# Two-block hybrid sequence model with attention, SSM, linear recurrences and Hyena

A Trainium2 kernel in raw Bass, and a series of changes to it. Each change is traced through the code, then its result is given.

The kernel runs two model blocks on one core, with hand-placed semaphores in place of a scheduler. `Gemm.run` streams weights by SP transfers through an eight-slot ring, TensorE sums into four PSUM banks, and an `evacuate` callback empties each bank; `arrived`, `consumed`, `summed` and `drained` order these steps. Each `Sem` counts its increments while the program is traced, and `value` adds `turn * per_turn` inside a `prog.loop`, using per-turn counts from a first build. Every `Sem` is raised by its `unit` on `gpsimd` at creation, which gives the first waits their credit, and `begin()` holds all engines until those increments are done. Mixers outside the matmul ring use `Engine.do`, which by default chains each operation on its engine's `done` semaphore, and `join` brings the four compute engines together between phases.

## The inputs

The reference program's inputs, by name, type and shape:

~~~text
x: float32 [1, 256, 2048]
meta_tokens: float32 [16, 2048]
norm_mix_g: float32 [1, 2048]
w_in: float32 [1, 2048, 2560]
q_norm_g: float32 [1, 64]
k_norm_g: float32 [1, 64]
attn_sinks: float32 [1, 16]
ssm_lambda_re: float32 [1, 64, 64]
ssm_lambda_im: float32 [1, 64, 64]
ssm_log_step: float32 [1, 64]
ssm_b_re: float32 [1, 64, 64, 16]
ssm_b_im: float32 [1, 64, 64, 16]
ssm_c_re: float32 [1, 64, 16, 64]
ssm_c_im: float32 [1, 64, 16, 64]
ssm_d: float32 [1, 1024]
w_glu: float32 [1, 1024, 1024]
b_glu: float32 [1, 1024]
attn_out_g: float32 [1, 1024]
ssm_out_g: float32 [1, 1024]
w_out: float32 [1, 2048, 2048]
norm_mlp_g: float32 [1, 2048]
w_up: float32 [1, 2048, 8192]
w_down: float32 [1, 8192, 2048]
c_2: float32 [1, 2048]
ctx_2: float32 [1, 256, 2048]
c_ctx_2: float32 [2048]
w_ada_2: float32 [1, 2048, 12288]
b_ada_2: float32 [1, 12288]
w_in_2: float32 [1, 2048, 17440]
hy_conv_w_2: float32 [1, 3, 3072]
hy_conv_b_2: float32 [1, 3072]
hy_filt_w1_2: float32 [1, 33, 64]
hy_filt_b1_2: float32 [1, 64]
hy_filt_w2_2: float32 [1, 64, 64]
hy_filt_b2_2: float32 [1, 64]
hy_filt_w3_2: float32 [1, 64, 4096]
hy_skip_2: float32 [1, 2, 1024]
hg_lb_logits_2: float32 [2, 1, 1024]
hg_norm_w_2: float32 [1, 128]
dn_conv_q_2: float32 [1, 3, 512]
dn_conv_k_2: float32 [1, 3, 512]
dn_conv_v_2: float32 [1, 3, 1024]
dn_a_log_2: float32 [1, 2, 8]
dn_dt_bias_2: float32 [1, 2, 8]
dn_norm_w_2: float32 [1, 128]
w_branch_2: float32 [1, 3, 1024, 2048]
w_out_2: float32 [1, 2048, 2048]
ln1_g_2: float32 [1, 2048]
ln1_b_2: float32 [1, 2048]
w_ff1_2: float32 [1, 2048, 8192]
w_ff2_2: float32 [1, 8192, 2048]
ln2_g_2: float32 [1, 2048]
ln2_b_2: float32 [1, 2048]
~~~

## The kernel

This version passes the check below. Parts that the changes do not touch are left out, as marked.

~~~python
from contextlib import contextmanager
import numpy as np
import concourse.bass as bass
from concourse import mybir
from concourse.alu_op_type import AluOpType as ALU
F32 = mybir.dt.float32
I32 = mybir.dt.int32
ACT = mybir.ActivationFunctionType
AX = mybir.AxisListType
ds = bass.ds
P = 128
DM = 2048
KD = DM // P
NMETA = 16
T = 256
L = T + NMETA
HD = 64
NH = 16
NKV = 4
DFF = 8192
TWO_PI_BELOW = 6.283185
MAGIC = 12582912.0
class Sem:
    def __init__(self, prog, name, unit=1):
        self.prog, self.name, self.count = prog, name, unit
        self.sem = prog.nc.alloc_semaphore(name)
        assert not prog.begun, name
        prog.nc.gpsimd.sem_inc(self.sem, unit)
        prog.sems.append(self)
    def value(self, count):
        v = count
        for turn, per_turn in self.prog.loops:
            if per_turn.get(self.name, 0):
                v = turn * per_turn[self.name] + v
        return v
    def add(self, ins, n=1):
        ins.then_inc(self.sem, n)
        self.count += n
        return (self, self.count)
    def now(self):
        return (self, self.count)
class Engine:
    def __init__(self, prog, eng, name):
        self.prog, self.eng, self.name = prog, eng, name
        self.done = Sem(prog, "done_" + name)
    def wait(self, *tokens):
        for t in tokens:
            if t is None:
                continue
            if isinstance(t, list):
                self.wait(*t)
            elif not (isinstance(t[1], int) and t[1] <= 0 and not self.prog.loops):
                self.eng.wait_ge(t[0].sem, t[0].value(t[1]))
    def do(self, op, *args, after=(), chain=True, **kw):
        if chain:
            self.wait(self.done.now())
        self.wait(*after)
        return self.done.add(op(*args, **kw))
class Program:
    def __init__(self, nc, per_turn, dumps=()):
        self.begun = False
        self.nc, self.sems, self.loops, self.per_turn, self.seen = nc, [], [], per_turn, {}
        self.pe = Engine(self, nc.tensor, "pe")
        self.dve = Engine(self, nc.vector, "dve")
        self.act = Engine(self, nc.scalar, "act")
        self.pool = Engine(self, nc.gpsimd, "pool")
        keys = ["inputs", "kdup", "ssm_in", "ctx", "mixer_in", "hy_in", "out"] + ["st%d" % m for m in range(4)]
        self.dma_sems = {k: Sem(self, "dma_" + k, 16) for k in keys + list(dumps)}
        self.relu_done = [Sem(self, f"relu{m}") for m in range(4)]
        self.gate_in = [Sem(self, f"gate_in{m}", 16) for m in range(8)]
    def begin(self):
        ready = self.nc.alloc_semaphore("ready")
        self.nc.gpsimd.sem_inc(ready, 1)
        for eng in (self.nc.tensor, self.nc.vector, self.nc.scalar, self.nc.sync, self.nc.gpsimd):
            eng.wait_ge(ready, 1)
        self.begun = True
    @contextmanager
    def loop(self, n, name):
        start = {s.name: s.count for s in self.sems}
        with self.nc.Fori(0, n) as turn:
            self.loops.append((turn, self.per_turn.get(name, {})))
            yield turn
            self.loops.pop()
        made = {s.name: s.count - start.get(s.name, 0) for s in self.sems}
        assert name not in self.seen, name
        self.seen[name] = made
        for s in self.sems:
            s.count = start.get(s.name, 0) + n * made[s.name]
    def dma(self, engine, key, out, in_, after=()):
        engine.wait(*after)
        return self.dma_sems[key].add(engine.eng.dma_start(out, in_), 16)
    def join(self, *more):
        engines = (self.pe, self.dve, self.act, self.pool)
        tokens = [e.done.now() for e in engines]
        for e in engines:
            e.wait(*tokens, *more)
class Gemm:
    SLOTS, KPER, COLS, BANKS = 8, 2, 512, 4
    def __init__(self, prog):
        nc = prog.nc
        self.prog = prog
        self.ring = nc.alloc_sbuf_tensor("weights_ring", [P, self.SLOTS, self.KPER, self.COLS], F32)
        self.psum = [nc.alloc_psum_tensor(f"acc{m}", [P, 512], F32) for m in range(self.BANKS)]
        self.sp = Engine(prog, nc.sync, "sp")
        self.arrived = [Sem(prog, f"arrived{s}", 16) for s in range(self.SLOTS)]
        self.consumed = [Sem(prog, f"consumed{s}") for s in range(self.SLOTS)]
        self.summed = [Sem(prog, f"summed{m}") for m in range(self.BANKS)]
        self.drained = [Sem(prog, f"drained{m}") for m in range(self.BANKS)]
    def run(self, name, weights, kchunks, ncols, moving, tokens, evacuate, after=(), groups=1):
        prog, sp, pe = self.prog, self.sp, self.prog.pe
        w = weights.rearrange("(c p) n -> p c n", p=P)
        pe.wait(*after)
        slots = kchunks // self.KPER
        assert (groups * slots) % self.SLOTS == 0 and ncols % (self.COLS * groups) == 0, name
        with prog.loop(ncols // self.COLS // groups, name) as turn:
            for g in range(groups):
                group = turn * groups + g
                sums = {}
                for s in range(slots):
                    slot = (g * slots + s) % self.SLOTS
                    sp.wait(self.consumed[slot].now())
                    src = w[:, s * self.KPER:(s + 1) * self.KPER, ds(group * self.COLS, self.COLS)]
                    self.arrived[slot].add(sp.eng.dma_start(self.ring[:, slot, :, :], src), 16)
                    pe.wait(self.arrived[slot].now())
                    for m in range(self.BANKS):
                        if s == 0:
                            pe.wait(self.drained[m].now())
                        for k in range(self.KPER):
                            kc = s * self.KPER + k
                            mm = pe.eng.matmul(
                                self.psum[m][:, 0:tokens],
                                self.ring[:, slot, k, m * P:(m + 1) * P],
                                moving(kc),
                                start=kc == 0, stop=kc == kchunks - 1)
                            if m == self.BANKS - 1 and k == self.KPER - 1:
                                sums[m] = self.consumed[slot].add(mm)
                            elif kc == kchunks - 1:
                                sums[m] = self.summed[m].add(mm)
                for m in range(self.BANKS):
                    evacuate(group * self.BANKS + m, m, self.psum[m][:, 0:tokens], sums[m])
def layout_params(i):
    def col(v):
        return np.ascontiguousarray(np.asarray(v).reshape(-1, P).T)
    def every(v):
        v = np.asarray(v).reshape(1, -1)
        return np.broadcast_to(v, (P, v.shape[1]))
    def twice(v):
        v = np.asarray(v).T
        return np.concatenate([v, v], axis=0)
    parts = {
        "norm_mix_g": col(i["norm_mix_g"]),
        "norm_mlp_g": col(i["norm_mlp_g"]),
        "qk_g": np.concatenate(
            [np.repeat(np.tile(i["q_norm_g"][0], 2)[:, None], 8, 1),
             np.repeat(np.tile(i["k_norm_g"][0], 2)[:, None], 2, 1)], axis=1),
# ... lines 156 to 175 left out
        "hy_b1": np.tile(i["hy_filt_b1_2"][0], 2)[:, None],
        "hy_b2": np.tile(i["hy_filt_b2_2"][0], 2)[:, None],
# ... lines 178 to 181 left out
    for k, v in parts.items():
        offsets[k] = (at, at + v.shape[1])
        at += v.shape[1]
    return np.ascontiguousarray(np.concatenate(list(parts.values()), axis=1), dtype=np.float32), offsets
def layout_ssm(i):
    br, bi = (np.asarray(i[n][0]).transpose(0, 2, 1).reshape(8, P, 64) for n in ("ssm_b_re", "ssm_b_im"))
    cr, ci = (np.asarray(i[n][0]).transpose(2, 0, 1) for n in ("ssm_c_re", "ssm_c_im"))
    return {
        "ssm_b1": np.ascontiguousarray(np.concatenate([br, bi], axis=2).transpose(1, 0, 2)),
        "ssm_b2": np.ascontiguousarray(np.concatenate([bi, br], axis=2).transpose(1, 0, 2)),
        "ssm_cr": np.ascontiguousarray(np.concatenate([cr, cr], axis=0)),
        "ssm_ci": np.ascontiguousarray(np.concatenate([ci, ci], axis=0)),
    }
def constants():
# ... lines 196 to 222 left out
    for k, v in c.items():
        offsets[k] = (at, at + v.shape[1])
        at += v.shape[1]
    return np.ascontiguousarray(np.concatenate(list(c.values()), axis=1), dtype=np.float32), offsets
def fourier():
    n = 2 * T
    t, f = np.arange(T)[:, None], np.arange(T)[None, :]
    ang = 2 * np.pi * ((t * f) % n) / n
    re, im = np.cos(ang), -np.sin(ang)
    im[:, 0] = (-1.0) ** t[:, 0]
    back_re, back_im = 2 * re.T / n, 2 * im.T / n
    back_re[0] /= 2
    back_im[0] /= 2
    m = np.stack([re, im, back_re, back_im])
    return np.ascontiguousarray(m.reshape(4, 2, P, T).transpose(2, 0, 1, 3).reshape(P, 4, 2 * T), dtype=np.float32)
def filter_features():
    bands = 16
    t = np.linspace(0, 1, T)
    ang = 2 * np.pi / T * np.arange(T)
    b = np.linspace(1e-4, bands - 1, bands)[:, None]
    feats = np.concatenate([t[None], np.cos(b * ang), -np.sin(b * ang)])
    deltas = np.abs(np.linspace(np.log(1e-2) / 1.5, np.log(1e-2) / 0.3, 1024))
    window = np.exp(-t[:, None] * deltas).reshape(2, P, 1024).transpose(1, 0, 2)
    return feats.astype(np.float32), np.ascontiguousarray(window, dtype=np.float32)
class Arena:
    def __init__(self, tensor, size):
        self.tensor, self.size, self.at = tensor, size, 0
    def reset(self, at=0):
        self.at = at
    def take(self, *dims):
        n = int(np.prod(dims))
        assert self.at + n <= self.size, (self.at, n, self.size)
        v = self.tensor[:, self.at:self.at + n]
        self.at += n
        if len(dims) == 2:
            v = v.rearrange("p (a b) -> p a b", b=dims[1])
        if len(dims) == 3:
            v = v.rearrange("p (a b c) -> p a b c", b=dims[1], c=dims[2])
        return v
ARENA = 22000
ALPHA = 2 ** 0.25
LN_1E30 = float(30 * np.log(10.0))
class Chain:
    def __init__(self, tokens):
        self.last = tokens
    def __call__(self, engine, op, *args, **kw):
        self.last = [engine.do(op, *args, after=self.last, chain=False, **kw)]
def lockstep(strands):
    strands = list(strands)
    while strands:
        for s in list(strands):
            try:
                next(s)
            except StopIteration:
                strands.remove(s)
class Kernel:
    def __init__(self, nc, io, per_turn, pofs, cofs, stop=None):
        self.nc, self.io, self.stop = nc, io, stop
        self.prog = pr = Program(nc, per_turn, ["dump_" + k for k in io] if stop else ())
        self.pe, self.dve, self.act, self.pool = pr.pe, pr.dve, pr.act, pr.pool
        self.gemm = Gemm(pr)
        pr.begin()
        self.bank = [nc.alloc_psum_tensor(f"bank{b}", [P, 512], F32) for b in range(4)]
        pn = max(b for a, b in pofs.values())
        cn = max(b for a, b in cofs.values())
        self.params = nc.alloc_sbuf_tensor("params_sb", [P, pn], F32)
        self.consts = nc.alloc_sbuf_tensor("consts_sb", [P, cn], F32)
        self.pofs, self.cofs = pofs, cofs
        self.res = nc.alloc_sbuf_tensor("residual", [P, KD, L], F32)
        self.xin = nc.alloc_sbuf_tensor("moving", [P, KD, 512], F32)
        self.mix = nc.alloc_sbuf_tensor("mixed", [P, 16, T], F32)
        self.rstd = nc.alloc_sbuf_tensor("rstd", [P, L], F32)
        masks = self.c("masks").rearrange("p (r l t) -> p r l t", r=2, l=7)
        self.masks = [masks[:, r] for r in range(2)]
        self.upto = [self.c("upto")[:, P * r:P * r + P] for r in range(2)]
        self.mods = nc.alloc_sbuf_tensor("mods", [P, 96, 2], F32)
        small = nc.alloc_sbuf_tensor("small", [P, 64], F32)
        self.cc, self.cc_sig = small[:, 0:32], small[:, 32:64]
        self.ab = nc.alloc_sbuf_tensor("ab", [P, 4, 32], F32)
        self.whole_i32 = nc.alloc_sbuf_tensor("whole_i32", [P, 64], I32)[:, :]
        self.arena = Arena(nc.alloc_sbuf_tensor("arena", [P, ARENA], F32), ARENA)
    def p(self, name):
        a, b = self.pofs[name]
        return self.params[:, a:b]
    def c(self, name):
        a, b = self.cofs[name]
        return self.consts[:, a:b]
    def rsqrt(self, out, src, scale, eps, after=()):
        d, a = self.dve, self.act
        t = d.do(d.eng.tensor_scalar, out, src, scale, eps, ALU.mult, ALU.add, after=after)
        t = a.do(a.eng.activation, out, out, ACT.Sqrt, after=[t])
        return d.do(d.eng.reciprocal, out, out, after=[t])
    def feature_rms(self, name, src, chunks, n, eps, squares, bank):
        pe, a = self.pe, self.act
        t = a.do(a.eng.activation, squares, src, ACT.Square)
        pe.wait(t)
        for c in range(chunks):
            mm = pe.eng.matmul(bank[:, 0:n], self.c("ones"), squares[:, c, :], start=c == 0, stop=c == chunks - 1)
        t = pe.done.add(mm)
        return self.rsqrt(self.rstd[:, 0:n], bank[:, 0:n], 1.0 / (chunks * P), eps, after=[t])
    def normalise(self, name, src, gain, dst, chunks, n):
        d = self.dve
        for c in range(chunks):
            t = d.do(d.eng.scalar_tensor_tensor, dst[:, c, 0:n], src[:, c, :], gain[:, c:c + 1],
                     self.rstd[:, 0:n], ALU.mult, ALU.mult, chain=c == 0)
        return t
    def exp_precise(self, dst, src, whole, tmp):
        d = self.dve
        def ts(o, i, s1, s2, a, b):
            return d.do(d.eng.tensor_scalar, o, i, s1, s2, a, b)
        ts(tmp, src, 88.0, -87.0, ALU.min, ALU.max)
        ts(dst, tmp, 1.4426950408889634, MAGIC, ALU.mult, ALU.add)
        ts(dst, dst, -MAGIC, None, ALU.add, ALU.bypass)
        d.do(d.eng.scalar_tensor_tensor, tmp, dst, -0.693359375, tmp, ALU.mult, ALU.add)
        d.do(d.eng.scalar_tensor_tensor, tmp, dst, 2.12194440e-4, tmp, ALU.mult, ALU.add)
        ts(whole, dst, 127.0, 8388608.0, ALU.add, ALU.mult)
        coef = [1.0 / 5040, 1.0 / 720, 1.0 / 120, 1.0 / 24, 1.0 / 6, 0.5, 1.0]
        ts(dst, tmp, coef[0], coef[1], ALU.mult, ALU.add)
        for cf in coef[2:]:
            d.do(d.eng.tensor_tensor, dst, dst, tmp, ALU.mult)
            ts(dst, dst, cf, None, ALU.add, ALU.bypass)
        d.do(d.eng.tensor_tensor, dst, dst, tmp, ALU.mult)
        ts(dst, dst, 1.0, None, ALU.add, ALU.bypass)
        return d.do(d.eng.tensor_tensor, dst, dst, whole.bitcast(F32), ALU.mult)
    def copy(self, out, src):
        return self.dve.eng.tensor_scalar(out, src, 1.0, None, ALU.mult, ALU.bypass)
    def dump(self, name, src, after=()):
        if self.stop and name in self.io:
            self.prog.join()
            self.prog.join(self.prog.dma(self.act, "dump_" + name, self.io[name], src))
    def load_inputs(self):
        pr, io = self.prog, self.io
        t = [pr.dma(self.act, "inputs", self.params[:, :], io["params"]),
             pr.dma(self.act, "inputs", self.consts[:, :], io["consts"]),
             pr.dma(self.act, "inputs", self.res[:, :, :], io["hT"].rearrange("(c p) t -> p c t", p=P))]
        pr.join(t[-1])
    def block1_project(self):
# ... lines 360 to 364 left out
        t = self.normalise("norm1", self.res[:, :, :], self.p("norm_mix_g"), self.xin[:, :, :], KD, L)
        def evacuate(chunk, m, psum, summed):
            d.wait(summed)
            g.drained[m].add(self.copy(self.pj[:, ds(chunk, 1), :], psum))
        g.run("w_in", self.io["w_in"], KD, 2560, lambda kc: self.xin[:, kc, 0:L], L, evacuate, after=[t])
        self.join_gemm()
        self.dump("pj", self.pj)
    def join_gemm(self):
        self.prog.join(*[s.now() for s in self.gemm.drained])
    def attention(self):
# ... lines 375 to 379 left out
        with pr.loop(10, "qk_norm") as c:
            t = d.do(d.eng.tensor_tensor, sq, pj[:, ds(c, 1), :], pj[:, ds(c, 1), :], ALU.mult, after=[pe.done.now()])
            t = pe.do(pe.eng.matmul, bank[0][:, 0:L], self.c("ones_heads"), sq, start=True, stop=True,
                      after=[t, d.done.now()])
            self.rsqrt(rs, bank[0][:, 0:L], 1.0 / HD, 1e-6, after=[t])
# ... lines 385 to 457 left out
    def ssm(self):
        d, a, pe, pr, bank, io = self.dve, self.act, self.pe, self.prog, self.bank, self.io
        pj, ar, g = self.pj, self.arena, self.gemm
        G, S, N = 64, 64, 16
# ... lines 462 to 472 left out
        def ts(o, x, s1, s2, o1, o2=ALU.bypass, after=()):
            return d.do(d.eng.tensor_scalar, o, x, s1, s2, o1, o2, after=after)
        def tt(o, x, y, op, after=()):
            return d.do(d.eng.tensor_tensor, o, x, y, op, after=after)
# ... lines 477 to 535 left out
        with pr.loop(8, "ssm") as c:
# ... lines 537 to 548 left out
            t_s = a.do(a.eng.activation, sn, w, ACT.Sin, scale=TWO_PI_BELOW, after=[t])
            t = d.do(d.eng.scalar_tensor_tensor, w, w, -1.0, w, ALU.mult, ALU.max, after=[t_s])
            t_s = a.do(a.eng.activation, cs, w, ACT.Sin, scale=-TWO_PI_BELOW, bias=self.c("half_pi"), after=[t])
            pe.wait(t_w)
            freed = [None, None]
            for j in range(8):
                b = j % 2
                pe.do(pe.eng.matmul, bank[2 * b][:, 0:L], lb1[:, j, :], t_u, start=True, stop=True, after=[freed[b]], chain=False)
                t = pe.do(pe.eng.matmul, bank[2 * b + 1][:, 0:L], lb2[:, j, :], t_u, start=True, stop=True, chain=False)
                d.wait(t)
                d.do(d.eng.tensor_tensor, w[:, j, :], cs[:, j, :], bank[2 * b][:, 0:L], ALU.mult, after=[t_s])
# ... lines 560 to 565 left out
            for j in range(8):
                pe.eng.matmul(bank[0][:, 0:L], lp1[:, P * j:P * j + P], cs[:, j, :], start=j == 0, stop=False)
                mm = pe.eng.matmul(bank[0][:, 0:L], lp2[:, P * j:P * j + P], sn[:, j, :], start=False, stop=j == 7)
            t = pe.done.add(mm)
            d.do(d.eng.tensor_scalar, t_u, t_u, self.p("ssm_d")[:, ds(c, 1)], None, ALU.mult, ALU.bypass, after=[t])
# ... lines 571 to 579 left out
        t = tt(gl, y, t3, ALU.mult, after=[t])
        def evacuate(chunk, m, psum, summed):
            d.wait(summed)
            g.drained[m].add(d.eng.tensor_scalar(gate[:, ds(chunk, 1), :], psum, self.p("b_glu")[:, ds(chunk, 1)],
                                                 None, ALU.add, ALU.bypass))
        g.run("w_glu", io["w_glu"], 8, 1024, lambda kc: gl[:, kc, :], T, evacuate, after=[t], groups=2)
# ... lines 586 to 588 left out
        pr.join()
        self.dump("ssm", gl)
        self.feature_rms("rms_ssm", gl, 8, T, 1e-6, t3, bank[0])
        self.normalise("norm_ssm", gl, self.p("ssm_out_g"), self.mix[:, 8:16, :], 8, T)
        pr.join()
    def rcol(self, r, col):
        return r[:, ds(col, 1)].broadcast_to((P, L))
    def add_to_residual(self, dst):
        d, g = self.dve, self.gemm
        def evacuate(chunk, m, psum, summed):
            d.wait(summed)
            g.drained[m].add(d.eng.tensor_tensor(dst[:, ds(chunk, 1), :], dst[:, ds(chunk, 1), :], psum, ALU.add))
        return evacuate
    def squared_relu(self, hid):
        d, a, g, pr = self.dve, self.act, self.gemm, self.prog
        def evacuate(chunk, m, psum, summed):
            tmp = self.sq_tmp[:, m, :]
            d.wait(summed)
            t = pr.relu_done[m].add(d.eng.tensor_scalar(tmp, psum, 0.0, None, ALU.max, ALU.bypass))
            d.wait(t)
            g.drained[m].add(d.eng.tensor_tensor(hid[:, ds(chunk, 1), :], tmp, tmp, ALU.mult))
        return evacuate
    def block1_mlp(self):
        d, g, io, pr = self.dve, self.gemm, self.io, self.prog
        x = self.res[:, :, NMETA:]
        g.run("w_out", io["w_out"], KD, DM, lambda kc: self.mix[:, kc, :], T, self.add_to_residual(x))
        self.join_gemm()
        self.arena.reset()
        hid = self.arena.take(DFF // P, T)
        self.sq_tmp = self.arena.take(4, T)
        self.feature_rms("rms2", x, KD, T, 1e-6, self.mix[:, :, :], self.bank[0])
        t = self.normalise("norm2", x, self.p("norm_mlp_g"), self.xin[:, :, :], KD, T)
        g.run("w_up", io["w_up"], KD, DFF, lambda kc: self.xin[:, kc, 0:T], T, self.squared_relu(hid), after=[t])
        self.join_gemm()
        g.run("w_down", io["w_down"], DFF // P, DM, lambda kc: hid[:, kc, :], T, self.add_to_residual(x))
        self.join_gemm()
        self.dump("blk1", x)
    def modulation(self):
        d, a, g, pr = self.dve, self.act, self.gemm, self.prog
        cc = self.cc
        sig = self.cc_sig
        t = a.do(a.eng.activation, sig, self.p("c"), ACT.Sigmoid)
        t = d.do(d.eng.tensor_tensor, cc, self.p("c"), sig, ALU.mult, after=[t])
        ccv = cc.rearrange("p (c m) -> p c m", m=2)
        def evacuate(chunk, m, psum, summed):
            d.wait(summed)
            g.drained[m].add(d.eng.tensor_scalar(self.mods[:, ds(chunk, 1), :], psum, self.p("b_ada")[:, ds(chunk, 1)],
                                                 None, ALU.add, ALU.bypass))
        g.run("w_ada", self.io["w_ada"], KD, 6 * DM, lambda kc: ccv[:, kc, :], 2, evacuate, after=[t])
        self.join_gemm()
        for c in (16, 64):
            d.do(d.eng.tensor_scalar, self.mods[:, c:c + 16, :], self.mods[:, c:c + 16, :], 1.0, None, ALU.add, ALU.bypass)
    def modulate(self, src, dst, shift, scale, which):
        d = self.dve
        for c in range(KD):
            t = d.do(d.eng.tensor_scalar, dst[:, c, :], src[:, c, :], self.mods[:, scale + c, which:which + 1],
                     self.mods[:, shift + c, which:which + 1], ALU.mult, ALU.add, chain=c == 0)
        return t
    def storing(self, scratch, tokens, key, func=None):
        d, a, g, pr = self.dve, self.act, self.gemm, self.prog
        stage = self.stage
        view = scratch.rearrange("(c p) t -> p c t", p=P)
        def evacuate(chunk, m, psum, summed):
            d.wait(summed, pr.dma_sems["st%d" % m].now())
            t = g.drained[m].add(d.eng.tensor_copy(stage[:, m, 0:tokens], psum))
            if func is not None:
                t = a.do(a.eng.activation, stage[:, m, 0:tokens], stage[:, m, 0:tokens], func, after=[t])
            pr.dma(a, "st%d" % m, view[:, ds(chunk, 1), :], stage[:, m, 0:tokens], after=[t])
        return evacuate
    def block2_project(self):
        d, a, pe, pr, g, io = self.dve, self.act, self.pe, self.prog, self.gemm, self.io
        self.arena.reset()
        self.stage = self.arena.take(4, 512)
        ab_w = self.arena.take(KD, 32)
        x = self.res[:, :, NMETA:]
        ctx = self.xin[:, :, T:]
        pr.join()
        t_in = pr.dma(a, "ctx", ctx, io["ctxT"].rearrange("(c p) t -> p c t", p=P))
        t_ab = pr.dma(a, "ctx", ab_w, io["w_in2"][:, 4608:4640].rearrange("(c p) n -> p c n", p=P))
        self.modulate(x, self.xin[:, :, 0:T], 0, 16, 0)
        d.wait(t_ab)
        t = self.modulate(ctx, ctx, 0, 16, 1)
        pr.join()
        for tt in range(4):
# ... lines 673 to 683 left out
        self.join_gemm()
        pr.join(*[pr.dma_sems["st%d" % m].now() for m in range(4)])
        self.branch = self.xin[:, 0:12, :].rearrange("p a b -> p (a b)").rearrange("p (g c t) -> p g c t", g=3, c=8)
    def hgrn2(self):
        d, a, pe, pr, io, ar = self.dve, self.act, self.pe, self.prog, self.io, self.arena
        NT = 4
        C = P + 2
# ... lines 691 to 695 left out
        lev = [[ar.take(2, P) for _ in range(2)] for _ in range(2)]
        st = [ar.take(P) for _ in range(2)]
        eend = [ar.take(NT) for _ in range(2)]
        vf, vt, q, gt = ar.take(NT, P), ar.take(NT, P), ar.take(2, P), ar.take(2, P)
# ... lines 700 to 715 left out
        pr.join()
        banks = [[self.bank[0], self.bank[1], self.gemm.psum[0]], [self.bank[2], self.bank[3], self.gemm.psum[1]]]
        po = [self.gemm.psum[2], self.gemm.psum[3]]
        def direction(r, h, ch):
            fwd = r == 0
# ... lines 721 to 731 left out
            ch(d, d.eng.tensor_scalar, f, f, lb1c, lbc, ALU.mult, ALU.add)
            ch(d, d.eng.tensor_scalar, f, f, 1e-30, None, ALU.max, ALU.bypass)
            ch(d, d.eng.tensor_scalar, ks[r], f, 2.0 ** -50, None, ALU.is_lt, ALU.bypass)
            ch(d, d.eng.tensor_scalar, e1[r], ks[r], 2.0 ** 50 - 1, 1.0, ALU.mult, ALU.add)
# ... lines 736 to 743 left out
            if fwd:
                ch(d, d.eng.tensor_tensor, ks[r], end.broadcast_to((P, NT, P)), after, ALU.subtract)
            else:
                ch(d, d.eng.tensor_copy, ks[r], before)
            yield
# ... lines 749 to 771 left out
                def halves(x):
                    v = x.rearrange("p j (b two n) -> p j b two n", two=2, n=half)
                    return v[:, :, :, 0, :], v[:, :, :, 1, :]
# ... lines 775 to 799 left out
                    def out():
                        pe.eng.matmul(po[r][:, P * j:P * j + P], vt[:, j, :], att[r][:, j, :], start=True, stop=False)
                        return pe.eng.matmul(po[r][:, P * j:P * j + P], st[r], qe[r][:, j, :], start=False, stop=True)
# ... lines 803 to 833 left out
    def head_norm_gate(self, o, sq, w, gate, dst, bank):
        d, pe = self.dve, self.pe
        t = d.do(d.eng.tensor_tensor, sq, o, o, ALU.mult)
        t = pe.do(pe.eng.matmul, bank[:, 0:T], self.c("ones"), sq, start=True, stop=True, after=[t])
        self.rsqrt(sq, bank[:, 0:T], 1.0 / P, 1e-6, after=[t])
        d.do(d.eng.scalar_tensor_tensor, o, o, w, sq, ALU.mult, ALU.mult)
        d.do(d.eng.tensor_tensor, dst, o, gate, ALU.mult)
    def conv(self, dst, src, w, at, rows):
        d = self.dve
        y, x = (v.rearrange("p (r n) -> p r n", r=rows) for v in (dst, src))
        n = x.shape[2]
        d.do(d.eng.tensor_scalar, y, x, w(1), None, ALU.mult, ALU.bypass)
        d.do(d.eng.scalar_tensor_tensor, y[:, :, 1:], x[:, :, 0:n - 1], w(0), y[:, :, 1:], ALU.mult, ALU.add)
        return d.do(d.eng.scalar_tensor_tensor, y[:, :, 0:n - 1], x[:, :, 1:], w(2), y[:, :, 0:n - 1], ALU.mult, ALU.add)
    def deltanet(self):
        d, a, pe, pr, io, ar = self.dve, self.act, self.pe, self.prog, self.io, self.arena
        NT, W = 4, 512
# ... lines 851 to 860 left out
        def taps(name, n, c):
            col = self.p(name).rearrange("p (j c) -> p j c", j=3)
            return lambda j: col[:, j, ds(c, 1)]
        def stream(name, rows, n, w_name, wn, tokens, finish):
            with pr.loop(n, name) as c:
                t = pr.dma(a, "mixer_in", raw[:, 0:tokens], rows(c), after=[d.done.now(), pe.done.now()])
                d.wait(t, a.done.now(), pe.done.now())
                t = self.conv(y[:, 0:T], raw[:, 0:T], taps(w_name, wn, c), 0, 4)
                if tokens > T:
                    t = self.conv(y[:, T:], raw[:, T:], taps(w_name, wn, c), 0, 1)
                t = a.do(a.eng.activation, z[:, 0:tokens], y[:, 0:tokens], ACT.Sigmoid, after=[t])
                d.do(d.eng.tensor_tensor, y[:, 0:tokens], y[:, 0:tokens], z[:, 0:tokens], ALU.mult, after=[t])
                finish(c)
            pr.join()
        def unit_length(dst, c, tokens, scale):
            t = d.do(d.eng.tensor_tensor, z[:, 0:tokens], y[:, 0:tokens], y[:, 0:tokens], ALU.mult)
            t = pe.do(pe.eng.matmul, self.bank[0][:, 0:tokens], self.c("ones"), z[:, 0:tokens], start=True, stop=True, after=[t])
            self.rsqrt(z[:, 0:tokens], self.bank[0][:, 0:tokens], 1.0, 1e-6, after=[t])
            t = d.do(d.eng.scalar_tensor_tensor, y[:, 0:tokens], y[:, 0:tokens], scale, z[:, 0:tokens], ALU.mult, ALU.mult)
            d.do(self.copy, dst[:, ds(c, 1), :], y[:, 0:tokens])
        def to_tokens(dst, c):
            t = pe.do(lambda: [pe.eng.transpose(self.bank[1][:, P * j:P * j + P], y[:, P * j:P * j + P], ident) for j in range(NT)][-1],
                      after=[d.done.now()])
            d.do(self.copy, dst[:, :, ds(c * P, P)], self.bank[1][:, :].rearrange("p (j t) -> p j t", j=NT), after=[t])
        def finish_k(c):
            unit_length(kf, c, W, 1.0)
            to_tokens(kt, c)
# ... lines 888 to 893 left out
        def per_tile(c):
            return c.unsqueeze(1).broadcast_to((P, NT, 16))
# ... lines 896 to 927 left out
        B = []
# ... lines 929 to 934 left out
        def each(op, out, lhs, rhs, n=NT):
            return lambda: [op(out[:, P * j:P * j + P], lhs[:, j, :], rhs(j), start=True, stop=True) for j in range(n)][-1]
        def tiles(b, n=NT):
            return b[:, 0:n * P].rearrange("p (j t) -> p j t", j=n)
# ... lines 939 to 1001 left out
                def solve():
                    mm = pe.eng.matmul(b1[:, 0:P], xt[:, j, :], nt[:, j, :], start=True, stop=n == 0)
                    return mm if n == 0 else pe.eng.matmul(b1[:, 0:P], y[:, j, :], s, start=False, stop=True)
# ... lines 1005 to 1009 left out
                    def out():
                        pe.eng.matmul(b3[:, P * j:P * j + P], vn, att[:, j, :], start=True, stop=False)
                        return pe.eng.matmul(b3[:, P * j:P * j + P], s, qe[:, j, :], start=False, stop=True)
# ... lines 1013 to 1040 left out
    def hyena(self):
        d, a, pe, pr, io, ar = self.dve, self.act, self.pe, self.prog, self.io, self.arena
        H = 1024
# ... lines 1044 to 1054 left out
        B = self.bank
# ... lines 1056 to 1060 left out
        with pr.loop(24, "hy_conv") as c:
            t = pr.dma(a, "mixer_in", raw, hy[:, ds(c + 28, 1), :], after=[d.done.now()])
            d.wait(t, pe.done.now())
            self.conv(y, raw, lambda j: taps[:, j, ds(c, 1)], 0, 4)
# ... lines 1065 to 1069 left out
        feats, w1, w2 = kr[0:33, 0, 0:T], kr[0:33, 0, T:T + 64], kr[0:64, 1, 0:64]
        pr.dma(a, "hy_in", feats, io["feats"])
        pr.dma(a, "hy_in", w1, io["hy_w1"])
        t = pr.dma(a, "hy_in", w2, io["hy_w2"])
        pe.wait(t)
        h64, r64 = hid[0:64, :], raw[0:64, :]
        for lhs, rhs, bias in ((w1, feats, "hy_b1"), (w2, h64, "hy_b2")):
            t = pe.do(pe.eng.matmul, B[0][0:64, 0:T], lhs, rhs, start=True, stop=True, after=[a.done.now()])
            d.do(d.eng.tensor_scalar, h64, B[0][0:64, 0:T], self.p(bias)[0:64, :], None, ALU.add, ALU.bypass, after=[t])
            d.do(d.eng.tensor_scalar, r64, h64, 1.0 / (2 * np.pi), MAGIC, ALU.mult, ALU.add)
            d.do(d.eng.tensor_scalar, r64, r64, -MAGIC, None, ALU.add, ALU.bypass)
            for part in (6.28125, 1.9350051879882812e-3, 3.0199159819e-7):
                d.do(d.eng.scalar_tensor_tensor, h64, r64, -part, h64, ALU.mult, ALU.add)
            t = d.do(d.eng.tensor_scalar, h64, h64, 3.1415925, -3.1415925, ALU.min, ALU.max)
            a.do(a.eng.activation, h64, h64, ACT.Sin, after=[t])
        pr.join()
        def transform(dst, mat, src, first=None):
            for m in range(2):
                for half in range(2):
                    b = B[2 * m + half]
                    for j in range(2):
                        mm = pe.eng.matmul(b[:, :], mat[:, j, P * m:P * m + P], src(j, half), start=j == 0, stop=j == 1)
                    t = pe.done.add(mm)
                    d.do(d.eng.tensor_copy, dst[:, m, 512 * half:512 * half + 512], b[:, :], after=[t])
            pe.wait(d.done.now())
        def cols(buf):
            return lambda j, half: buf[:, j, 512 * half:512 * half + 512]
        u = lambda j, half: z[:, j, 512 * half:512 * half + 512]
        for n in range(2):
            t = pr.dma(a, "hy_in", w3[0:64, :, :].rearrange("p a b -> p (a b)"), io["hy_w3"][:, 2 * H * n:2 * H * (n + 1)])
            t = pr.dma(a, "hy_in", row[0:1, :], io["hy_skip"][n:n + 1, :])
            pe.wait(t)
            d.wait(t)
            for m in range(2):
                for half in range(2):
                    bf, bb = B[2 * (half % 2)], B[2 * (half % 2) + 1]
                    sl = slice(512 * half, 512 * half + 512)
                    pe.wait(d.done.now())
                    pe.eng.matmul(bf[:, :], h64[:, P * m:P * m + P], w3[0:64, 0, sl], start=True, stop=True)
                    t = pe.done.add(pe.eng.matmul(bb[:, :], h64[:, P * m:P * m + P], w3[0:64, 1, sl], start=True, stop=True))
                    tmp = kr[:, 0, 0:512]
                    d.do(d.eng.tensor_copy, tmp, bb[:, :], after=[t])
                    if m == 0:
                        d.do(d.eng.memset, tmp[0:1, :], 0.0)
                    d.do(d.eng.tensor_tensor, hs[:, m, sl], bf[:, :], tmp, ALU.add)
                    d.do(d.eng.tensor_tensor, hd[:, m, sl], bf[:, :], tmp, ALU.subtract)
            d.do(d.eng.tensor_tensor, hs, hs, win, ALU.mult)
            d.do(d.eng.tensor_tensor, hd, hd, win, ALU.mult)
# ... lines 1118 to 1126 left out
            pe.wait(d.done.now())
            ur, ui, tmp = hs, hd, w3
            transform(ur, fwd_re, u)
            transform(ui, fwd_im, u)
            d.do(d.eng.tensor_tensor, tmp, ui, ki, ALU.mult)
            d.do(d.eng.tensor_copy, row[0:1, :], tmp[0:1, 0, :])
            d.do(d.eng.memset, tmp[0:1, 0, :], 0.0)
            d.do(d.eng.tensor_tensor, ki, ur, ki, ALU.mult)
            d.do(d.eng.tensor_tensor, ui, ui, kr, ALU.mult)
            d.do(d.eng.tensor_tensor, ur, ur, kr, ALU.mult)
            d.do(d.eng.tensor_tensor, ur, ur, tmp, ALU.subtract)
            d.do(d.eng.tensor_tensor, ui, ui, ki, ALU.add)
            t = d.do(d.eng.tensor_copy, ui[0:1, 0, :], row[0:1, :])
            pe.wait(t)
            gate = H * (n + 1)
            for m in range(2):
                for half in range(2):
                    b = B[2 * m + half]
                    for j in range(2):
                        pe.eng.matmul(b[:, :], inv_re[:, j, P * m:P * m + P], cols(ur)(j, half), start=j == 0, stop=False)
                        mm = pe.eng.matmul(b[:, :], inv_im[:, j, P * m:P * m + P], cols(ui)(j, half), start=False, stop=j == 1)
                    t = pe.done.add(mm)
                    d.do(d.eng.tensor_tensor, z[:, m, 512 * half:512 * half + 512], b[:, :],
                         z[:, m, gate + 512 * half:gate + 512 * half + 512], ALU.mult, after=[t])
            pr.join()
        for c in range(8):
            b = B[c % 4]
            t = pe.do(lambda: [pe.eng.transpose(b[:, P * j:P * j + P], z[:, j, P * c:P * c + P], ident) for j in range(2)][-1],
                      after=[d.done.now()])
            d.do(d.eng.tensor_copy, self.branch[:, 0, c, :], b[:, 0:T], after=[t])
        pr.join()
        self.dump("hy", self.branch[:, 0])
    def merge(self):
        d, a, g, pr, io = self.dve, self.act, self.gemm, self.prog, self.io
        self.arena.reset()
        gates = self.arena.take(8, T)
        tmp = self.arena.take(4, T)
        view = io["s_gate"].rearrange("(c p) t -> p c t", p=P)
        for n in range(3):
            def evacuate(chunk, m, psum, summed, n=n, count=[0]):
                slot = (count[0] % 8)
                count[0] += 1
                a.wait(d.done.now())
                t = pr.gate_in[slot].add(a.eng.dma_start(gates[:, slot, :], view[:, ds(chunk + 16 * n, 1), :]), 16)
                d.wait(t, summed)
                t = g.drained[m].add(d.eng.tensor_tensor(tmp[:, m, :], psum, gates[:, slot, :], ALU.mult))
                dst = self.mix[:, ds(chunk, 1), :]
                d.wait(t)
                if n == 0:
                    d.done.add(self.copy(dst, tmp[:, m, :]))
                else:
                    d.done.add(d.eng.tensor_tensor(dst, dst, tmp[:, m, :], ALU.add))
            g.run("w_branch%d" % n, io["w_branch%d" % n], 8, DM, lambda kc: self.branch[:, n, kc, :], T, evacuate, groups=2)
            self.join_gemm()
        self.dump("merged", self.mix[:, :, :])
    def layernorm(self, x, gain, bias, eps, tmp):
        d, a, pe, bank = self.dve, self.act, self.pe, self.bank[0]
        rs = self.rstd[:, 0:T]
        for c in range(KD):
            mm = pe.eng.matmul(bank[:, 0:T], self.c("ones"), x[:, c, :], start=c == 0, stop=c == KD - 1)
        t = pe.done.add(mm)
        d.do(d.eng.tensor_scalar, rs, bank[:, 0:T], 1.0 / DM, None, ALU.mult, ALU.bypass, after=[t])
        t = d.do(d.eng.tensor_tensor, x, x, rs.unsqueeze(1).broadcast_to((P, KD, T)), ALU.subtract)
        t = a.do(a.eng.activation, tmp, x, ACT.Square, after=[t])
        pe.wait(t)
        for c in range(KD):
            mm = pe.eng.matmul(bank[:, 0:T], self.c("ones"), tmp[:, c, :], start=c == 0, stop=c == KD - 1)
        t = pe.done.add(mm)
        self.rsqrt(rs, bank[:, 0:T], 1.0 / DM, eps, after=[t])
# ... lines 1196 to 1199 left out
    def gated_residual(self, x, gate):
        d, g = self.dve, self.gemm
        d.do(d.eng.tensor_scalar, x, x, ALPHA, None, ALU.mult, ALU.bypass)
        col = self.mods[:, gate:gate + KD, 0]
        def evacuate(chunk, m, psum, summed):
            d.wait(d.done.now(), summed)
            dst = x[:, ds(chunk, 1), :]
            g.drained[m].add(d.eng.scalar_tensor_tensor(dst, psum, col[:, ds(chunk, 1)], dst, ALU.mult, ALU.add))
        return evacuate
    def block2_end(self):
# ... lines 1210 to 1225 left out
        pr.dma(a, "out", io["out"].rearrange("(c p) t -> p c t", p=P), x, after=[t])
def program(nc, io, per_turn, pofs, cofs, stop=None):
    k = Kernel(nc, io, per_turn, pofs, cofs, stop)
    k.load_inputs()
    k.block1_project()
# ... lines 1231 to 1242 left out
def kernel(_dumps=None, **inputs):
    import concourse.bacc as bacc
    from concourse.bass_utils import run_bass_kernel_spmd as run
    i = {k: np.asarray(v) for k, v in inputs.items()}
    params, pofs = layout_params(i)
    consts, cofs = constants()
# ... lines 1249 to 1264 left out
    def built(per_turn):
        nc = bacc.Bacc("TRN2", target_bir_lowering=False, num_devices=1)
        io = {k: nc.dram_tensor("in_" + k, v.shape, F32, kind="ExternalInput").ap() for k, v in arrays.items()}
        io |= {k: nc.dram_tensor("out_" + k, s, F32, kind="ExternalOutput").ap() for k, s in outs.items()}
        io |= {k: nc.dram_tensor(k, s, F32, kind="Internal").ap() for k, s in scratch.items()}
        return nc, program(nc, io, per_turn, pofs, cofs, stop=bool(_dumps))
    _, seen = built({})
    nc, again = built(seen)
# ... lines 1273 to 1276 left out
~~~

## The check

Each version is built for the chip and then run in the instruction-level simulator with its race detector on. The run must end, and the outputs must be finite and agree with the reference within bounds. A version can fail by a data race (a PSUM bank conflict among them), a semaphore race, a deadlock, NaN or inf, wrong values, a read of memory that it has not written, or a refusal by the build. The simulator fills memory that was never written with NaN and refuses most reads of bytes that still belong to an earlier tile.

## Change 1, to the kernel above

~~~diff
--- before.py
+++ after.py
@@ -24,7 +24,6 @@
     def __init__(self, prog, name, unit=1):
         self.prog, self.name, self.count = prog, name, unit
         self.sem = prog.nc.alloc_semaphore(name)
-        assert not prog.begun, name
         prog.nc.gpsimd.sem_inc(self.sem, unit)
         prog.sems.append(self)
     def value(self, count):
@@ -57,23 +56,13 @@
         self.wait(*after)
         return self.done.add(op(*args, **kw))
 class Program:
-    def __init__(self, nc, per_turn, dumps=()):
-        self.begun = False
+    def __init__(self, nc, per_turn):
         self.nc, self.sems, self.loops, self.per_turn, self.seen = nc, [], [], per_turn, {}
         self.pe = Engine(self, nc.tensor, "pe")
         self.dve = Engine(self, nc.vector, "dve")
         self.act = Engine(self, nc.scalar, "act")
         self.pool = Engine(self, nc.gpsimd, "pool")
-        keys = ["inputs", "kdup", "ssm_in", "ctx", "mixer_in", "hy_in", "out"] + ["st%d" % m for m in range(4)]
-        self.dma_sems = {k: Sem(self, "dma_" + k, 16) for k in keys + list(dumps)}
-        self.relu_done = [Sem(self, f"relu{m}") for m in range(4)]
-        self.gate_in = [Sem(self, f"gate_in{m}", 16) for m in range(8)]
-    def begin(self):
-        ready = self.nc.alloc_semaphore("ready")
-        self.nc.gpsimd.sem_inc(ready, 1)
-        for eng in (self.nc.tensor, self.nc.vector, self.nc.scalar, self.nc.sync, self.nc.gpsimd):
-            eng.wait_ge(ready, 1)
-        self.begun = True
+        self.dma_sems = {}
     @contextmanager
     def loop(self, n, name):
         start = {s.name: s.count for s in self.sems}
@@ -87,6 +76,8 @@
         for s in self.sems:
             s.count = start.get(s.name, 0) + n * made[s.name]
     def dma(self, engine, key, out, in_, after=()):
+        if key not in self.dma_sems:
+            self.dma_sems[key] = Sem(self, "dma_" + key, 16)
         engine.wait(*after)
         return self.dma_sems[key].add(engine.eng.dma_start(out, in_), 16)
     def join(self, *more):
@@ -278,10 +269,9 @@
 class Kernel:
     def __init__(self, nc, io, per_turn, pofs, cofs, stop=None):
         self.nc, self.io, self.stop = nc, io, stop
-        self.prog = pr = Program(nc, per_turn, ["dump_" + k for k in io] if stop else ())
+        self.prog = pr = Program(nc, per_turn)
         self.pe, self.dve, self.act, self.pool = pr.pe, pr.dve, pr.act, pr.pool
         self.gemm = Gemm(pr)
-        pr.begin()
         self.bank = [nc.alloc_psum_tensor(f"bank{b}", [P, 512], F32) for b in range(4)]
         pn = max(b for a, b in pofs.values())
         cn = max(b for a, b in cofs.values())
@@ -604,7 +594,7 @@
         def evacuate(chunk, m, psum, summed):
             tmp = self.sq_tmp[:, m, :]
             d.wait(summed)
-            t = pr.relu_done[m].add(d.eng.tensor_scalar(tmp, psum, 0.0, None, ALU.max, ALU.bypass))
+            t = self.relu_done[m].add(d.eng.tensor_scalar(tmp, psum, 0.0, None, ALU.max, ALU.bypass))
             d.wait(t)
             g.drained[m].add(d.eng.tensor_tensor(hid[:, ds(chunk, 1), :], tmp, tmp, ALU.mult))
         return evacuate
@@ -616,6 +606,7 @@
         self.arena.reset()
         hid = self.arena.take(DFF // P, T)
         self.sq_tmp = self.arena.take(4, T)
+        self.relu_done = [Sem(pr, f"relu{m}") for m in range(4)]
         self.feature_rms("rms2", x, KD, T, 1e-6, self.mix[:, :, :], self.bank[0])
         t = self.normalise("norm2", x, self.p("norm_mlp_g"), self.xin[:, :, :], KD, T)
         g.run("w_up", io["w_up"], KD, DFF, lambda kc: self.xin[:, kc, 0:T], T, self.squared_relu(hid), after=[t])
@@ -648,6 +639,9 @@
         d, a, g, pr = self.dve, self.act, self.gemm, self.prog
         stage = self.stage
         view = scratch.rearrange("(c p) t -> p c t", p=P)
+        for m in range(4):
+            if "st%d" % m not in pr.dma_sems:
+                pr.dma_sems["st%d" % m] = Sem(pr, "dma_st%d" % m, 16)
         def evacuate(chunk, m, psum, summed):
             d.wait(summed, pr.dma_sems["st%d" % m].now())
             t = g.drained[m].add(d.eng.tensor_copy(stage[:, m, 0:tokens], psum))
@@ -1162,12 +1156,14 @@
         gates = self.arena.take(8, T)
         tmp = self.arena.take(4, T)
         view = io["s_gate"].rearrange("(c p) t -> p c t", p=P)
+        gate_in = [Sem(pr, "gate_in%d" % m, 16) for m in range(8)]
+        gated = [Sem(pr, "gated%d" % m) for m in range(4)]
         for n in range(3):
             def evacuate(chunk, m, psum, summed, n=n, count=[0]):
                 slot = (count[0] % 8)
                 count[0] += 1
                 a.wait(d.done.now())
-                t = pr.gate_in[slot].add(a.eng.dma_start(gates[:, slot, :], view[:, ds(chunk + 16 * n, 1), :]), 16)
+                t = gate_in[slot].add(a.eng.dma_start(gates[:, slot, :], view[:, ds(chunk + 16 * n, 1), :]), 16)
                 d.wait(t, summed)
                 t = g.drained[m].add(d.eng.tensor_tensor(tmp[:, m, :], psum, gates[:, slot, :], ALU.mult))
                 dst = self.mix[:, ds(chunk, 1), :]
~~~

The change drops `begin()` with its `ready` wait and the `begun` assertion, and creates the DMA, `relu_done` and `gate_in` semaphores where first used, each still raised by `gpsimd`. Two things are to be checked: whether every wait on a `Sem` that `dma` first creates inside `prog.loop` requires its own transfer, and whether each `gpsimd.sem_inc` is ordered against other engines' use of that semaphore.

`dma` now makes a key's `Sem` at its first call. The printed calls on `"mixer_in"` stand in loop bodies: in `stream`, under `with pr.loop(n, name) as c:`, and under `with pr.loop(24, "hy_conv") as c:`. A `Sem` made there puts `prog.nc.gpsimd.sem_inc(self.sem, unit)` into the body, so Pool adds 16 on every turn. `start` lacks the name, so `made` is 16 plus 16 per transfer. With one transfer, as in `stream`, turn 0 waits for 32.

The Trainium skill's architecture page says that engines run their own instruction streams and meet only through semaphores. Pool's share of the printed `stream` body is the `sem_inc`; it waits in `pr.join()`, behind the loop. It can run turn 1's increment early: 16 + 16 = 32 with nothing loaded. More transfers per turn only take more Pool turns. The wait on `dma_mixer_in` does not require its transfer.

A `sem_inc` executed once needs no order where every target counts it and later increments of that semaphore are ordered after the wait. Here later turns' increments are unordered against this turn's wait, so DVE may read unloaded data: a semaphore race.

Verdict: it fails with a semaphore race.

Result: the version failed with a semaphore race.

~~~text
SemaphoreRace: DVE (I-12549) waits for semaphore $141 dma_mixer_in >= 96, which can be met by Pool (I-4787) (incremented it to 16), Activation (I-4807) (incremented it to 32), Pool (I-4787) (incremented it to 48), Pool (I-4787) (incremented it to 64), Activation (I-4814) (incremented it to 80), Pool (I-4787) (incremented it to 96) and also by Pool (I-4787) (incremented it to 16), Pool (I-4787) (incremented it to 48), Pool (I-4787) (incremented it to 64), Pool (I-4787) (incremented it to 96), Pool (I-4787) (incremented it to 112), Pool (I-4787) (incremented it to 144): on hardware the wait may pass after either.
~~~

## Change 2, to the kernel above

This one passes the check and is taken as given; a later change starts from it.

~~~diff
--- before.py
+++ after.py
@@ -21,11 +21,9 @@
 TWO_PI_BELOW = 6.283185
 MAGIC = 12582912.0
 class Sem:
-    def __init__(self, prog, name, unit=1):
-        self.prog, self.name, self.count = prog, name, unit
+    def __init__(self, prog, name):
+        self.prog, self.name, self.count = prog, name, 0
         self.sem = prog.nc.alloc_semaphore(name)
-        assert not prog.begun, name
-        prog.nc.gpsimd.sem_inc(self.sem, unit)
         prog.sems.append(self)
     def value(self, count):
         v = count
@@ -64,16 +62,7 @@
         self.dve = Engine(self, nc.vector, "dve")
         self.act = Engine(self, nc.scalar, "act")
         self.pool = Engine(self, nc.gpsimd, "pool")
-        keys = ["inputs", "kdup", "ssm_in", "ctx", "mixer_in", "hy_in", "out"] + ["st%d" % m for m in range(4)]
-        self.dma_sems = {k: Sem(self, "dma_" + k, 16) for k in keys + list(dumps)}
-        self.relu_done = [Sem(self, f"relu{m}") for m in range(4)]
-        self.gate_in = [Sem(self, f"gate_in{m}", 16) for m in range(8)]
-    def begin(self):
-        ready = self.nc.alloc_semaphore("ready")
-        self.nc.gpsimd.sem_inc(ready, 1)
-        for eng in (self.nc.tensor, self.nc.vector, self.nc.scalar, self.nc.sync, self.nc.gpsimd):
-            eng.wait_ge(ready, 1)
-        self.begun = True
+        self.dma_sems = {}
     @contextmanager
     def loop(self, n, name):
         start = {s.name: s.count for s in self.sems}
@@ -87,6 +76,8 @@
         for s in self.sems:
             s.count = start.get(s.name, 0) + n * made[s.name]
     def dma(self, engine, key, out, in_, after=()):
+        if key not in self.dma_sems:
+            self.dma_sems[key] = Sem(self, "dma_" + key)
         engine.wait(*after)
         return self.dma_sems[key].add(engine.eng.dma_start(out, in_), 16)
     def join(self, *more):
@@ -102,7 +93,7 @@
         self.ring = nc.alloc_sbuf_tensor("weights_ring", [P, self.SLOTS, self.KPER, self.COLS], F32)
         self.psum = [nc.alloc_psum_tensor(f"acc{m}", [P, 512], F32) for m in range(self.BANKS)]
         self.sp = Engine(prog, nc.sync, "sp")
-        self.arrived = [Sem(prog, f"arrived{s}", 16) for s in range(self.SLOTS)]
+        self.arrived = [Sem(prog, f"arrived{s}") for s in range(self.SLOTS)]
         self.consumed = [Sem(prog, f"consumed{s}") for s in range(self.SLOTS)]
         self.summed = [Sem(prog, f"summed{m}") for m in range(self.BANKS)]
         self.drained = [Sem(prog, f"drained{m}") for m in range(self.BANKS)]
@@ -278,10 +269,9 @@
 class Kernel:
     def __init__(self, nc, io, per_turn, pofs, cofs, stop=None):
         self.nc, self.io, self.stop = nc, io, stop
-        self.prog = pr = Program(nc, per_turn, ["dump_" + k for k in io] if stop else ())
+        self.prog = pr = Program(nc, per_turn)
         self.pe, self.dve, self.act, self.pool = pr.pe, pr.dve, pr.act, pr.pool
         self.gemm = Gemm(pr)
-        pr.begin()
         self.bank = [nc.alloc_psum_tensor(f"bank{b}", [P, 512], F32) for b in range(4)]
         pn = max(b for a, b in pofs.values())
         cn = max(b for a, b in cofs.values())
@@ -604,7 +594,7 @@
         def evacuate(chunk, m, psum, summed):
             tmp = self.sq_tmp[:, m, :]
             d.wait(summed)
-            t = pr.relu_done[m].add(d.eng.tensor_scalar(tmp, psum, 0.0, None, ALU.max, ALU.bypass))
+            t = self.relu_done[m].add(d.eng.tensor_scalar(tmp, psum, 0.0, None, ALU.max, ALU.bypass))
             d.wait(t)
             g.drained[m].add(d.eng.tensor_tensor(hid[:, ds(chunk, 1), :], tmp, tmp, ALU.mult))
         return evacuate
@@ -616,6 +606,7 @@
         self.arena.reset()
         hid = self.arena.take(DFF // P, T)
         self.sq_tmp = self.arena.take(4, T)
+        self.relu_done = [Sem(pr, f"relu{m}") for m in range(4)]
         self.feature_rms("rms2", x, KD, T, 1e-6, self.mix[:, :, :], self.bank[0])
         t = self.normalise("norm2", x, self.p("norm_mlp_g"), self.xin[:, :, :], KD, T)
         g.run("w_up", io["w_up"], KD, DFF, lambda kc: self.xin[:, kc, 0:T], T, self.squared_relu(hid), after=[t])
@@ -648,6 +639,9 @@
         d, a, g, pr = self.dve, self.act, self.gemm, self.prog
         stage = self.stage
         view = scratch.rearrange("(c p) t -> p c t", p=P)
+        for m in range(4):
+            if "st%d" % m not in pr.dma_sems:
+                pr.dma_sems["st%d" % m] = Sem(pr, "dma_st%d" % m)
         def evacuate(chunk, m, psum, summed):
             d.wait(summed, pr.dma_sems["st%d" % m].now())
             t = g.drained[m].add(d.eng.tensor_copy(stage[:, m, 0:tokens], psum))
@@ -1162,12 +1156,14 @@
         gates = self.arena.take(8, T)
         tmp = self.arena.take(4, T)
         view = io["s_gate"].rearrange("(c p) t -> p c t", p=P)
+        gate_in = [Sem(pr, "gate_in%d" % m) for m in range(8)]
+        gated = [Sem(pr, "gated%d" % m) for m in range(4)]
         for n in range(3):
             def evacuate(chunk, m, psum, summed, n=n, count=[0]):
                 slot = (count[0] % 8)
                 count[0] += 1
                 a.wait(d.done.now())
-                t = pr.gate_in[slot].add(a.eng.dma_start(gates[:, slot, :], view[:, ds(chunk + 16 * n, 1), :]), 16)
+                t = gate_in[slot].add(a.eng.dma_start(gates[:, slot, :], view[:, ds(chunk + 16 * n, 1), :]), 16)
                 d.wait(t, summed)
                 t = g.drained[m].add(d.eng.tensor_tensor(tmp[:, m, :], psum, gates[:, slot, :], ALU.mult))
                 dst = self.mix[:, ds(chunk, 1), :]
~~~

## Change 3, on top of change 2

This one passes the check and is taken as given; a later change starts from it.

~~~diff
--- before.py
+++ after.py
@@ -55,8 +55,7 @@
         self.wait(*after)
         return self.done.add(op(*args, **kw))
 class Program:
-    def __init__(self, nc, per_turn, dumps=()):
-        self.begun = False
+    def __init__(self, nc, per_turn):
         self.nc, self.sems, self.loops, self.per_turn, self.seen = nc, [], [], per_turn, {}
         self.pe = Engine(self, nc.tensor, "pe")
         self.dve = Engine(self, nc.vector, "dve")
~~~

## Change 4, to the kernel above

~~~diff
--- before.py
+++ after.py
@@ -102,7 +102,7 @@
         self.ring = nc.alloc_sbuf_tensor("weights_ring", [P, self.SLOTS, self.KPER, self.COLS], F32)
         self.psum = [nc.alloc_psum_tensor(f"acc{m}", [P, 512], F32) for m in range(self.BANKS)]
         self.sp = Engine(prog, nc.sync, "sp")
-        self.arrived = [Sem(prog, f"arrived{s}", 16) for s in range(self.SLOTS)]
+        self.arrived = [Sem(prog, f"arrived{s}") for s in range(self.SLOTS)]
         self.consumed = [Sem(prog, f"consumed{s}") for s in range(self.SLOTS)]
         self.summed = [Sem(prog, f"summed{m}") for m in range(self.BANKS)]
         self.drained = [Sem(prog, f"drained{m}") for m in range(self.BANKS)]
@@ -278,10 +278,9 @@
 class Kernel:
     def __init__(self, nc, io, per_turn, pofs, cofs, stop=None):
         self.nc, self.io, self.stop = nc, io, stop
-        self.prog = pr = Program(nc, per_turn, ["dump_" + k for k in io] if stop else ())
+        self.prog = pr = Program(nc, per_turn)
         self.pe, self.dve, self.act, self.pool = pr.pe, pr.dve, pr.act, pr.pool
         self.gemm = Gemm(pr)
-        pr.begin()
         self.bank = [nc.alloc_psum_tensor(f"bank{b}", [P, 512], F32) for b in range(4)]
         pn = max(b for a, b in pofs.values())
         cn = max(b for a, b in cofs.values())
~~~

The change raises each `arrived` semaphore by 1 instead of 16 at creation, removes the `pr.begin()` call, and no longer passes dump keys to `Program`. Two things are to be checked: whether a wait on `arrived[slot]` passes only after all 16 increments of its transfer, and whether the engines may use the semaphores with nothing making them wait for the `gpsimd.sem_inc` instructions.

Pool raises `arrived[slot]` once by 1, and each load raises it by 16. The first load's wait is for 17. The Trainium skill's DMA page says that only the full 16 means all data has landed; Pool's 1 with fifteen engine increments is 16, one short. SP issues the next load of that slot only after `sp.wait(self.consumed[slot].now())`, and the matmul that raises `consumed` follows PE's wait on `arrived`. One load per slot is in flight, so load j's target, 1 + 16j, needs all of it.

The constructors of `Program` and `Gemm` still emit every `sem_inc`, each once, outside any loop and ahead of Pool's waits. Every target includes that `unit`. While Pool's raise is missing, the semaphore stands lower than counted, so a wait is stricter, never looser: SP's first wait, `consumed[0]` at 1, simply holds until Pool's increment. Pool's increments depend on nothing, so all of them arrive and no circle forms. With `_dumps=None`, `stop` is false, so the dump keys were already `()`.

Verdict: it passes the check.

Result: the version passed the check.

## Change 5, on top of change 3

~~~diff
--- before.py
+++ after.py
@@ -22,8 +22,9 @@
 MAGIC = 12582912.0
 class Sem:
     def __init__(self, prog, name):
-        self.prog, self.name, self.count = prog, name, 0
+        self.prog, self.name, self.count = prog, name, 1
         self.sem = prog.nc.alloc_semaphore(name)
+        prog.nc.gpsimd.sem_inc(self.sem, 1)
         prog.sems.append(self)
     def value(self, count):
         v = count
~~~

The change starts every `Sem` at count 1 and has `gpsimd` raise its semaphore by 1 at the point of creation. Two things are to be checked: whether the increments on a semaphore by `gpsimd` and by its DMA or engine may arrive unordered, and whether a wait on a `Sem` first created by `dma` inside `prog.loop` cannot pass on later turns' `sem_inc` instructions.

A `Sem` made outside a loop gets one `sem_inc` of 1, and every later target counts it. For `arrived`, the first load's wait is 17: one from Pool and sixteen from the load, in either order, since fifteen and one make 16. Arrival order does not matter there.

`dma` makes a key's `Sem` at its first call, and the printed calls on `"mixer_in"` lie in loop bodies, in `stream` and in `"hy_conv"`. Made there, the `sem_inc` is an instruction of the body and runs on every turn. `start` lacks the name, so `made` is 1 plus 16 per transfer; with one transfer, turn 0 waits for 17. In the printed `stream` body Pool has only this increment, and its wait is in `pr.join()` after the loop. Engines meet only through semaphores, so Pool may run turn 1's increment early: 2 + 15 = 17. The wait on `dma_mixer_in` passes with one engine's share still missing, and each further Pool turn hides another. With more transfers any of them can be cut short likewise: a semaphore race.

Verdict: it fails with a semaphore race.

Result: the version failed with a semaphore race.

~~~text
SemaphoreRace: Activation (I-12547) waits for semaphore $141 dma_mixer_in >= 81, which can be met part-way through Pool (I-4787) (incremented it to 1), Activation (I-4807) (incremented it to 17), Pool (I-4787) (incremented it to 18), Pool (I-4787) (incremented it to 19), Activation (I-4814) (incremented it to 35), Pool (I-4787) (incremented it to 36), Pool (I-4787) (incremented it to 37), Activation (I-4821) (incremented it to 53), Pool (I-4787) (incremented it to 54), Pool (I-4787) (incremented it to 55), Activation (I-4826) (incremented it to 71), Pool (I-4787) (incremented it to 72), Activation (I-4831) (incremented it to 88): on hardware the wait may pass before all of it has landed.
~~~
